# A change to a kernel

A Trainium2 kernel in Tile. Each change is traced through the code before it is run; then its result is given, and at the end why.

## The inputs

From the reference program:

~~~python
D_MODEL = 1024
BATCH = 1
SEQ = 256
DEPTH = 1
DEC_BATCH = 1
DEC_SEQ = 2048
PAST_LEN = 128
GRID_W = 64
WIN_ROWS = 8
WIN_COLS = 16
NA_HEADS = 8
NA_HEAD_DIM = D_MODEL // 16
NA_WIDTH = NA_HEADS * NA_HEAD_DIM
F_GROUPS = 8
F_GROUP_DIM = D_MODEL // 16
F_WIDTH = F_GROUPS * F_GROUP_DIM
MIX_WIDTH = NA_WIDTH + F_WIDTH
IN_WIDTH = 4 * NA_WIDTH + 2 * F_WIDTH
Q_BLOCK_COLS = 16
N_COL_BLOCKS = GRID_W // Q_BLOCK_COLS
K_SLAB_COLS = 2 * Q_BLOCK_COLS
RMS_EPS = 1e-6
NEG_INF = -1e30
kernel_name = 'hybrid_na_fourier_encoder'
_drawn_inputs = setup_inputs
def setup_inputs(seed: int = 0) -> dict:
    key = jax.random.key(seed)
    ks = jax.random.split(key, 12)
    f32 = jnp.float32
    nrm = lambda k, shp: jax.random.normal(k, shp, f32)
    return {
        'x_prompt': nrm(ks[0], (BATCH, SEQ, D_MODEL)),
        'x_sample': nrm(ks[1], (DEC_BATCH, DEC_SEQ, D_MODEL)),
        'w_in': nrm(ks[2], (DEPTH, D_MODEL, IN_WIDTH)) * D_MODEL ** -0.5,
        'rpb': nrm(ks[3], (DEPTH, NA_HEADS, 2 * WIN_ROWS - 1, 2 * WIN_COLS - 1)) * 0.5,
        'w_fourier': nrm(ks[4], (DEPTH, F_WIDTH, F_WIDTH)) * F_WIDTH ** -0.5,
        'b_fourier': nrm(ks[5], (DEPTH, F_WIDTH)) * 0.01,
        'g_pre': 1.0 + 0.1 * nrm(ks[6], (DEPTH, D_MODEL)),
        'g_na': 1.0 + 0.1 * nrm(ks[7], (DEPTH, NA_WIDTH)),
        'g_f': 1.0 + 0.1 * nrm(ks[8], (DEPTH, F_WIDTH)),
        'w_out': nrm(ks[9], (DEPTH, MIX_WIDTH, D_MODEL)) * MIX_WIDTH ** -0.5,
        'g_post': 1.0 + 0.1 * nrm(ks[10], (DEPTH, D_MODEL)),
    }
def setup_inputs(seed=0):
    import zlib
    import numpy as np
    out = dict(_drawn_inputs(seed))
    spreads = {}
    factors = {'b_fourier': 7.811}
    for name, (base, spread) in spreads.items():
        noise = np.random.default_rng([zlib.crc32(name.encode()), seed]).standard_normal(out[name].shape)
        drawn = base * np.exp(spread * noise) if base else spread * noise
        out[name] = __import__('jax').numpy.asarray(drawn.astype(out[name].dtype))
    for name, factor in factors.items():
        out[name] = (out[name] * factor).astype(out[name].dtype)
    return out
~~~

## The kernel

This version passes the check below.

~~~python
from collections import deque
from contextlib import ExitStack
import numpy as np
import concourse.bacc as bacc
import concourse.bass as bass
import concourse.tile as tile
from concourse import mybir
from concourse.bass_utils import run_bass_kernel_spmd
F32 = mybir.dt.float32
F32R = mybir.dt.float32r
I32 = mybir.dt.int32
AF = mybir.ActivationFunctionType
ALU = mybir.AluOpType
PSUM = bass.MemoryType.PSUM
DRAM = bass.MemoryType.DRAM
TP, TS = 256, 2048
T = TP + TS
D = 1024
KC = 8
NA = 512
EPS = 1e-6
BIG = 1e30
NCOL = 1154
NG = 9
ORDER = [0, 1, 8, 2, 3, 4, 5, 6, 7]
LAG = 3
FS = 9
FN = 5
YB = 3
FR = 4
AS = 12
AR = 14
WS0 = 1
WB = 2
EB = 4
MEND = 108
MAN = {mybir.EngineType.Activation, mybir.EngineType.DVE, mybir.EngineType.Pool, mybir.EngineType.SP}
def constants():
    c = {}
    c["ident"] = np.eye(128, dtype=np.float32)
    n1 = np.arange(128)
    f1 = np.zeros((128, 128))
    for k1 in range(64):
        f1[:, 2 * k1] = np.cos(2 * np.pi * ((k1 * n1) % 128) / 128)
        f1[:, 2 * k1 + 1] = np.sin(2 * np.pi * ((k1 * n1) % 128) / 128) if k1 else (-1.0) ** n1
    c["f1"] = f1
    nrm = 1.0 / np.sqrt(2048 * 64)
    n2 = np.arange(16)
    d = np.zeros((128, 16, 128))
    for g in range(16):
        for kl in range(4):
            k1 = 4 * g + kl
            for k2 in range(16):
                if k1:
                    k = k1 + 128 * k2
                elif k2 < 8:
                    k = 128 * k2
                else:
                    k = 64 + 128 * (k2 - 8)
                co = np.cos(2 * np.pi * ((n2 * k) % 2048) / 2048) * nrm
                si = np.sin(2 * np.pi * ((n2 * k) % 2048) / 2048) * nrm
                ca = k2 * 4 + kl
                cb = 64 + ca
                r0 = (kl * 2) * 16 + n2
                r1 = (kl * 2 + 1) * 16 + n2
                if k1:
                    d[r0, g, ca] = co
                    d[r1, g, ca] = -si
                    d[r0, g, cb] = si
                    d[r1, g, cb] = co
                else:
                    r = r0 if k2 < 8 else r1
                    d[r, g, ca] = co
                    d[r, g, cb] = si
    c["d2"] = d
    dn = np.zeros((128, 2))
    dn[:16, 0] = ((-1.0) ** n2) * nrm
    c["dnyq"] = dn
    n = np.arange(256)[:, None]
    k = np.arange(129)[None, :]
    ang = 2 * np.pi * ((n * k) % 256) / 256
    f256 = np.concatenate([np.cos(ang), np.sin(ang)], axis=1) / np.sqrt(256 * 64)
    c["f256"] = f256.reshape(2, 128, 258).transpose(1, 0, 2)
    j = np.arange(64)
    a64 = 2 * np.pi * ((j[:, None] * j[None, :]) % 64) / 64
    cs = np.zeros((128, 2, 128))
    for b in range(2):
        s = slice(64 * b, 64 * b + 64)
        cs[s, 0, s] = np.cos(a64)
        cs[s, 1, s] = np.sin(a64)
    c["cs"] = cs
    cm = np.zeros((128, 2, 40))
    for p in range(128):
        cc = 31 - p % 32
        for b in range(2):
            qc = 32 * b + cc
            ws = min(max(qc - 8, 0), 48)
            kc = 24 * b + np.arange(40)
            cm[p, b] = np.where((kc >= ws) & (kc < ws + 16), 0.0, BIG)
    c["cmask"] = cm.reshape(128, 80)
    rm = np.zeros((128, 11))
    for p in range(128):
        rr = p // 32
        i = np.arange(11)
        rm[p] = np.where((i - rr >= 0) & (i - rr < 8), 0.0, BIG)
    c["rmask"] = rm
    return {k: np.ascontiguousarray(v.astype(np.float32)) for k, v in c.items()}
def layout(inp):
    a = {}
    x = np.concatenate([inp["x_prompt"].reshape(TP, D), inp["x_sample"].reshape(TS, D)], 0)
    a["xn"] = x
    a["xt"] = x.reshape(18, 128, KC, 128).transpose(0, 3, 2, 1)
    w = inp["w_in"][0].reshape(KC, 128, 6, 512)
    q, k, v, za, u, zf = [w[:, :, i] for i in range(6)]
    a["wvu"] = np.stack([m[:, :, h * 256:(h + 1) * 256].reshape(2, 4, 128, 256).transpose(0, 2, 1, 3)
                         for m in (v, u) for h in range(2)])
    a["wz"] = np.stack([m[:, :, h * 128:(h + 1) * 128].transpose(1, 0, 2) for m in (zf, za, k, q) for h in range(4)])
    rpb = inp["rpb"][0]
    rp = np.zeros((4, 8, 12, 79), rpb.dtype)
    for rr in range(4):
        rp[rr, :, :, 24:55] = rpb[:, 3 - rr:15 - rr, :]
    a["rp"] = rp.reshape(4, 96, 79)
    a["wf"] = inp["w_fourier"][0].reshape(4, 128, 512).transpose(1, 0, 2)
    a["bf"] = inp["b_fourier"][0].reshape(4, 128).T
    a["gpre"] = inp["g_pre"][0].reshape(KC, 128).T
    a["gmix"] = np.concatenate([inp["g_na"][0], inp["g_f"][0]]).reshape(8, 128).T
    a["wo"] = inp["w_out"][0].reshape(2, 4, 128, D)
    a["gpost"] = inp["g_post"][0].reshape(1, D)
    return {k: np.ascontiguousarray(v) for k, v in a.items()}
def pbc(ap, n=128):
    return bass.AP(tensor=ap.tensor, offset=ap.offset, ap=[[0, n]] + [list(d) for d in ap.ap[1:]])
def newton(nc, y, s, t):
    if y.shape[-1] == 1:
        nc.vector.scalar_tensor_tensor(out=t, in0=y, scalar=s, in1=y, op0=ALU.mult, op1=ALU.mult)
    else:
        nc.vector.tensor_tensor(out=t, in0=y, in1=y, op=ALU.mult)
        nc.vector.tensor_tensor(out=t, in0=t, in1=s, op=ALU.mult)
    nc.vector.tensor_scalar(t, t, -0.5, 1.5, ALU.mult, ALU.add)
def rsqrt_act(nc, pool, dst, ssum, n, scale):
    s = pool.tile([128, n], F32, tag="rs", name="rs")
    nc.vector.tensor_scalar(s, ssum, scale, EPS, ALU.mult, ALU.add)
    y = pool.tile([128, n], F32, tag="ry", name="ry")
    nc.scalar.activation(y, s, AF.Sqrt)
    nc.vector.reciprocal(y, y)
    t = pool.tile([128, n], F32, tag="rt", name="rt")
    newton(nc, y, s, t)
    nc.vector.tensor_tensor(out=dst, in0=y, in1=t, op=ALU.mult)
def rsqrt_dve(nc, pool, dst, ssum, n, scale):
    s = pool.tile([128, n], F32, tag="ds", name="ds")
    nc.vector.tensor_scalar(s, ssum, scale, EPS, ALU.mult, ALU.add)
    i = pool.tile([128, n], I32, tag="di", name="di")
    nc.vector.tensor_scalar(i, s.bitcast(I32), 1, None, ALU.logical_shift_right)
    nc.vector.tensor_scalar(i, i, -1, 0x5F3759DF, ALU.mult, ALU.add)
    y = i.bitcast(F32)
    t = pool.tile([128, n], F32, tag="dt", name="dt")
    for k in range(3):
        newton(nc, y, s, t)
        o = dst if k == 2 else pool.tile([128, n], F32, tag="dy%d" % k, name="dy")
        nc.vector.tensor_tensor(out=o, in0=y, in1=t, op=ALU.mult)
        y = o
def mm3(nc, out, lh, ll, rh, rl, first, last):
    nc.tensor.matmul(out, lh, rh, start=first, stop=False)
    nc.tensor.matmul(out, lh, rl, start=False, stop=False)
    nc.tensor.matmul(out, ll, rh, start=False, stop=last)
def build(tc, A, O):
    nc = tc.nc
    es = ExitStack()
    es.enter_context(tc.manual_schedule(engines={mybir.EngineType.PE}))
    cst = es.enter_context(tc.tile_pool(name="cst", bufs=1))
    dr = es.enter_context(tc.tile_pool(name="dr", bufs=1, space=DRAM))
    qD = dr.tile([4, 2, 64, 2, T], F32, name="qD")
    kD = dr.tile([4, 2, 64, 2, T], F32, name="kD")
    vD = dr.tile([2, 36, 32, 512], F32, name="vD")
    zD = dr.tile([2, 512, T], F32, name="zD")
    ZD = dr.tile([128, 16, 512], F32, name="ZD")
    uD = dr.tile([TP, 512], F32, name="uD")
    invD = dr.tile([1, T], F32, name="invD")
    sD = dr.tile([1, T], F32, name="sD")
    oD = dr.tile([T, D], F32, name="oD")
    yD = dr.tile([2, 4, 128, T], F32, name="yD")
    woD = dr.tile([2, 2, 4, 128, D], F32, name="woD")
    ident = cst.tile([128, 128], F32, name="ident")
    ones = cst.tile([128, 1], F32, name="ones")
    nc.vector.memset(ones, 1.0)
    gpre = cst.tile([128, KC], F32, name="gpre")
    gpq = cst.tile([128, KC], F32, name="gpq")
    gmix = cst.tile([128, KC], F32, name="gmix")
    bfs = cst.tile([128, 4], F32, name="bfs")
    invt = cst.tile([128, 18], F32, name="invt")
    invu = cst.tile([128, 16], F32, name="invu")
    invf = cst.tile([128, 18], F32, name="invf")
    inva = cst.tile([128, 18], F32, name="inva")
    dnyq = cst.tile([128, 2], F32, name="dnyq")
    cm = cst.tile([128, 2, 40], F32, name="cm")
    rmask = cst.tile([128, 11], F32, name="rmask")
    pf = ExitStack()
    gp = pf.enter_context(tc.tile_pool(name="gp", bufs=NG))
    ph = ExitStack()
    st = ph.enter_context(tc.tile_pool(name="st", bufs=2))
    hp = ph.enter_context(tc.tile_pool(name="hp", bufs=1))
    ps = ph.enter_context(tc.tile_pool(name="psA", bufs=5, space=PSUM))
    hH = hp.tile([128, KC, T], F32R, name="hH")
    hL = hp.tile([128, KC, T], F32R, name="hL")
    inv_bc = hp.tile([128, T], F32, name="inv_bc")
    def gt(shape, dtype, name):
        return gp.tile(shape, dtype, tag="g", name=name)
    def load(shape, src, name):
        t = gt(shape, F32, name)
        nc.sync.dma_start(t, src)
        return t
    def split(raw, shape, g, eng):
        eng.tensor_tensor(out=raw, in0=raw, in1=g.unsqueeze(2).to_broadcast(shape), op=ALU.mult)
        wh = gt(shape, F32R, "wh")
        nc.scalar.copy(wh, raw)
        wl = gt(shape, F32R, "wl")
        nc.vector.tensor_tensor(out=wl, in0=raw, in1=wh.bitcast(F32), op=ALU.subtract)
        return wh, wl
    WS = [128, 4, 256]
    def load_vu(i):
        return [load(WS, A["wvu"][i, j], "wr") for j in range(2)]
    def split_vu(raws, eng):
        return [split(raws[j], WS, gpre[:, 4 * j:4 * j + 4], eng) for j in range(2)]
    def xload(c):
        return load([128, KC, 128], A["xt"][c], "xr")
    raws = [load(WS, A["wvu"][0, 0], "wr")]
    nc.sync.dma_start(gpre, A["gpre"])
    xs = [xload(0)]
    raws.append(load(WS, A["wvu"][0, 1], "wr"))
    xs.append(xload(1))
    w = []
    for j in range(2):
        wh = gt(WS, F32R, "wh")
        wl = gt(WS, F32R, "wl")
        w.append((wh, wl))
    def split0(j):
        wh, wl = w[j]
        for k in range(4):
            g = gpre[:, 4 * j + k:4 * j + k + 1]
            nc.scalar.activation(wh[:, k], raws[j][:, k], AF.Copy, scale=g)
            nc.vector.scalar_tensor_tensor(out=wl[:, k], in0=raws[j][:, k], scalar=g, in1=wh[:, k].bitcast(F32),
                                           op0=ALU.mult, op1=ALU.subtract)
    split0(0)
    def proj_tok(out, cols, w):
        for k in range(KC):
            wh, wl = w[k // 4]
            mm3(nc, out, hH[:, k, cols], hL[:, k, cols], wh[:, k % 4, :], wl[:, k % 4, :], k == 0, k == KC - 1)
    def v_mm(t, w):
        p = ps.tile([128, 256], F32, tag="mm", name="pv")
        proj_tok(p, slice(t * 128, t * 128 + 128), w)
        return p
    def v_out(t, half, p):
        o = st.tile([128, 512], F32, tag="f", name="vo", bufs=3)
        nc.scalar.activation(o[:, :256], p, AF.Copy, scale=invt[:, t:t + 1])
        for r in range(2):
            nc.sync.dma_start(vD[:, 2 * t + r, :, half * 256:half * 256 + 256], o[64 * r:64 * r + 64, :256])
    f1 = st.tile([128, 128], F32, name="f1", bufs=1)
    f1h = st.tile([128, 128], F32R, name="f1h", bufs=1)
    f1l = st.tile([128, 128], F32R, name="f1l", bufs=1)
    for c in range(18):
        cs = slice(c * 128, c * 128 + 128)
        xr = xs[c]
        nc.scalar.copy(hH[:, :, cs], xr)
        (nc.gpsimd if c % 2 else nc.vector).tensor_tensor(out=hL[:, :, cs], in0=xr, in1=hH[:, :, cs].bitcast(F32),
                                                          op=ALU.subtract)
        if c == 0:
            split0(1)
        if True:
            nc.scalar.activation(xr, xr, AF.Square)
        else:
            nc.gpsimd.tensor_tensor(out=xr, in0=xr, in1=xr, op=ALU.mult)
        sq = st.tile([128, 128], F32, tag="sq", name="sq")
        nc.vector.tensor_reduce(out=sq, in_=xr.rearrange("p k t -> p t k"), axis=mybir.AxisListType.X, op=ALU.add)
        if c < 16:
            xs.append(xload(c + 2))
        if c == 16:
            raws = load_vu(1)
        vp = v_mm(c, w)
        if c % 2 == 0:
            psq, vp0 = sq, vp
        else:
            pst = ps.tile([128, 2], F32, tag="st", name="pst", bufs=1)
            nc.tensor.matmul(pst[:, 0:1], psq, ones, start=True, stop=True)
            nc.tensor.matmul(pst[:, 1:2], sq, ones, start=True, stop=True)
            rsqrt_act(nc, st, invt[:, c - 1:c + 1], pst, 2, 1.0 / D)
            v_out(c - 1, 0, vp0)
            v_out(c, 0, vp)
        if c == 7:
            for t, n in ((ident, "ident"), (gmix, "gmix"), (bfs, "bf"), (dnyq, "dnyq"), (rmask, "rmask"), (f1, "f1")):
                nc.sync.dma_start(t, A[n])
            nc.sync.dma_start(cm, A["cmask"].rearrange("p (b x) -> p b x", b=2))
            nc.vector.tensor_scalar(gpq, gpre, -0.125, None, ALU.mult)
            nc.scalar.copy(f1h, f1)
            nc.vector.tensor_tensor(out=f1l, in0=f1, in1=f1h.bitcast(F32), op=ALU.subtract)
    nc.sync.dma_start(invD.rearrange("o (t p) -> p (o t)", p=128), invt)
    nc.sync.dma_start(invu, invD[0:1, TP:].rearrange("o (p n) -> p (o n)", n=16))
    nc.sync.dma_start(inv_bc, pbc(invD[0:1, :]))
    w = split_vu(raws, nc.gpsimd)
    raws = load_vu(2)
    for t in range(18):
        v_out(t, 1, v_mm(t, w))
    pend = []
    def u_stage1(n2, half, uh, ul):
        pz = ps.tile([128, 256], F32, tag="pz", name="pz", bufs=2)
        mm3(nc, pz, f1h, f1l, uh[:, :256], ul[:, :256], True, True)
        z = st.tile([128, 512], F32, tag="f", name="z", bufs=3)
        nc.vector.tensor_copy(z[:, :256], pz)
        nc.sync.dma_start(ZD[:, n2, half * 256:half * 256 + 256], z[:, :256])
    BS = [128, KC, 128]
    for half in range(2):
        w = split_vu(raws, nc.gpsimd)
        if half == 0:
            raws = load_vu(3)
        hs = slice(half * 256, half * 256 + 256)
        for t in range(2):
            p = ps.tile([128, 256], F32, tag="mm", name="pu")
            proj_tok(p, slice(t * 128, t * 128 + 128), w)
            o = st.tile([128, 512], F32, tag="f", name="uo", bufs=3)
            nc.scalar.activation(o[:, :256], p, AF.Copy, scale=invt[:, t:t + 1])
            nc.sync.dma_start(uD[t * 128:t * 128 + 128, hs], o[:, :256])
        for n2 in range(16):
            p = ps.tile([128, 256], F32, tag="mm", name="pu")
            proj_tok(p, slice(TP + n2, T, 16), w)
            uf = st.tile([128, 512], F32, tag="f", name="uf", bufs=3)
            nc.scalar.activation(uf[:, :256], p, AF.Copy, scale=invu[:, n2:n2 + 1])
            uh = st.tile([128, 512], F32R, tag="fh", name="uh", bufs=2)
            nc.scalar.copy(uh[:, :256], uf[:, :256])
            ul = st.tile([128, 256], F32R, tag="ul", name="ul", bufs=1)
            nc.vector.tensor_tensor(out=ul, in0=uf[:, :256], in1=uh[:, :256].bitcast(F32), op=ALU.subtract)
            if pend:
                u_stage1(*pend.pop())
            pend.append((n2, half, uh, ul))
        if half == 1:
            nraw = load(BS, A["wz"][0], "wr")
            nw = split(nraw, BS, gpre, nc.gpsimd)
    u_stage1(*pend.pop())
    CH = [slice(0, 256)] + [slice(TP + 512 * i, TP + 512 * i + 512) for i in range(4)]
    for b in range(16):
        kind, blk = divmod(b, 4)
        wh, wl = nw
        if b < 15:
            nw = split(load(BS, A["wz"][b + 1], "wr"), BS, gpq if b + 1 >= 12 else gpre, nc.gpsimd)
        hf, c = divmod(b // 2, 4)
        if b % 2 == 0:
            wraw = load([128, D], A["wo"][hf, c], "wr")
        else:
            g = gmix[:, hf * 4 + c:hf * 4 + c + 1]
            oh = gt([128, D], F32R, "wh")
            nc.scalar.activation(oh, wraw, AF.Copy, scale=g)
            ol = gt([128, D], F32R, "wl")
            nc.vector.scalar_tensor_tensor(out=ol, in0=wraw, scalar=g, in1=oh.bitcast(F32), op0=ALU.mult,
                                           op1=ALU.subtract)
            nc.sync.dma_start(woD[hf, 0, c], oh.bitcast(F32))
            nc.sync.dma_start(woD[hf, 1, c], ol.bitcast(F32))
        rows = slice(blk * 128, blk * 128 + 128)
        for cs in CH:
            n = cs.stop - cs.start
            p = ps.tile([128, 512], F32, tag="mm", name="pz")
            for k in range(KC):
                mm3(nc, p[:, :n], wh[:, k, :], wl[:, k, :], hH[:, k, cs], hL[:, k, cs], k == 0, k == KC - 1)
            f = st.tile([128, 512], F32, tag="f", name="f", bufs=3)
            if kind < 3:
                nc.vector.tensor_tensor(out=f[:, :n], in0=p[:, :n], in1=inv_bc[:, cs], op=ALU.mult)
            else:
                nat = lambda a, i: a.rearrange("p (a r b c) -> p a r b c", r=4, b=2, c=32)[:, :, :, i, :]
                for i in range(2):
                    nc.vector.tensor_tensor(
                        out=f[:, :n].rearrange("p (a b r c) -> p a b r c", b=2, r=4, c=32)[:, :, i, :, ::-1],
                        in0=nat(p[:, :n], i), in1=nat(inv_bc[:, cs], i), op=ALU.mult)
            if kind < 2:
                nc.scalar.activation(f[:, :n], f[:, :n], AF.Silu)
                nc.sync.dma_start(zD[kind, rows, cs], f[:, :n])
            else:
                dst = kD if kind == 2 else qD
                fh = st.tile([128, 512], F32R, tag="fh", name="fh", bufs=2)
                nc.scalar.copy(fh[:, :n], f[:, :n])
                nc.gpsimd.tensor_tensor(out=f[:, :n].bitcast(F32R), in0=f[:, :n], in1=fh[:, :n].bitcast(F32),
                                        op=ALU.subtract)
                for i, src in enumerate((fh[:, :n].bitcast(F32), f[:, :n])):
                    nc.sync.dma_start(dst[blk, i, :, :, cs].rearrange("d h t -> h d t"), src)
    def load_z(gq):
        r = []
        for j in range(2):
            z = gt([128, 2, 512], F32, "zg")
            for i in range(2):
                g8 = (gq * 4 + 2 * j + i) * 8
                nc.sync.dma_start(z[:, i, :], ZD[g8:g8 + 8].rearrange("o n c -> (o n) c"))
            r += [z[:, 0, :], z[:, 1, :]]
        return r
    def load_d(j):
        return load([128, 8, 128], A["d2"][:, 8 * j:8 * j + 8, :], "d2")
    zgs = [load_z(0)]
    d2 = [load_d(0)]
    zgs.append(load_z(1))
    d2.append(load_d(1))
    ph.close()
    kp0 = es.enter_context(tc.tile_pool(name="kp0", bufs=1, side="right"))
    tp = es.enter_context(tc.tile_pool(name="tp", bufs=1, side="right"))
    jl = es.enter_context(tc.tile_pool(name="jl", bufs=3, side="right"))
    pq_ = ExitStack()
    sqp = pq_.enter_context(tc.tile_pool(name="sqp", bufs=1, side="right"))
    sqs = sqp.tile([128, T], F32, name="sqs")
    ab = pf.enter_context(tc.tile_pool(name="ab", bufs=1))
    pss = es.enter_context(tc.tile_pool(name="psS", bufs=2, space=PSUM))
    ptb = [pss.tile([128, 512], F32, name=f"ptb{i}", bufs=1) for i in range(2)]
    for x in ptb:
        nc.vector.memset(x, 0.0)
    p2 = ExitStack()
    ps = p2.enter_context(tc.tile_pool(name="psF", bufs=3, space=PSUM))
    pg = ExitStack()
    sm = pg.enter_context(tc.tile_pool(name="smF", bufs=1))
    f256 = sm.tile([128, 2, 258], F32, name="f256")
    nc.sync.dma_start(f256, A["f256"])
    up = sm.tile([128, 2, 512], F32, name="up")
    nc.sync.dma_start(up, uD.rearrange("(t p) c -> p t c", p=128))
    cs2 = sm.tile([128, 2, 128], F32, name="cs2")
    nc.sync.dma_start(cs2, A["cs"])
    wf = sm.tile([128, 4, 512], F32, name="wf")
    nc.sync.dma_start(wf, A["wf"])
    AB = []
    for c in range(4):
        th = ab.tile([128, 2, NCOL], F32R, name=f"abh{c}")
        tl = ab.tile([128, 2, NCOL], F32R, name=f"abl{c}")
        AB.append((th, tl))
    def split_ps(dh, dl, src):
        nc.scalar.copy(dh, src)
        nc.vector.tensor_tensor(out=dl, in0=src, in1=dh.bitcast(F32), op=ALU.subtract)
    def stage2(gq, zg, c):
        th, tl = AB[c]
        p = ps.tile([128, 4, 128], F32, tag="b", name="pab")
        for g in range(4):
            nc.tensor.matmul(p[:, g, :], zg[g][:, c * 128:c * 128 + 128], d2[gq // 2][:, (gq % 2) * 4 + g, :],
                             start=True, stop=True)
        for m in range(2):
            src = p[:, :, m * 64:m * 64 + 64].rearrange("p g (k l) -> p g k l", l=4)
            v = lambda a: a[:, m, :1024].rearrange("p (k q g l) -> p q g k l", k=16, q=4, g=4)[:, gq]
            split_ps(v(th), v(tl), src)
        if gq == 0:
            p = ps.tile([128, 2], F32, tag="a", name="pny")
            nc.tensor.matmul(p, zg[0][:, c * 128:c * 128 + 128], dnyq, start=True, stop=True)
            split_ps(th[:, :, 1024:1025], tl[:, :, 1024:1025], p.unsqueeze(2))
        if gq == 2:
            p = ps.tile([128, 2, 129], F32, tag="a", name="pup")
            for t in range(2):
                nc.tensor.matmul(p.rearrange("p m n -> p (m n)"), up[:, t, c * 128:c * 128 + 128], f256[:, t, :],
                                 start=t == 0, stop=t == 1)
            split_ps(th[:, :, 1025:1154], tl[:, :, 1025:1154], p)
    PQ = []
    def pq(m):
        th, tl = [], []
        for c in range(4):
            if c % 2 == 0:
                h = gt([128, 2, 512], F32R, "pqh")
                l = gt([128, 2, 512], F32R, "pql")
            p = ps.tile([128, 512], F32, tag="a", name="ppq")
            nc.tensor.matmul(p, cs2[:, m, :], wf[:, c, :], start=True, stop=True)
            split_ps(h[:, c % 2, :], l[:, c % 2, :], p)
            th.append(h[:, c % 2, :])
            tl.append(l[:, c % 2, :])
        PQ.append((th, tl))
    for gq in range(4):
        for c in range(4):
            stage2(gq, zgs[gq], c)
        if gq < 2:
            zgs.append(load_z(gq + 2))
        if gq == 2:
            pq(0)
    pq(1)
    pg.close()
    p2.close()
    pss = es.enter_context(tc.tile_pool(name="psS2", bufs=2, space=PSUM))
    ps = pf.enter_context(tc.tile_pool(name="psY", bufs=2, space=PSUM))
    def load_k(pool, pr, nq=4):
        kk, jobs = [], []
        n = 2 * T // nq
        for i in range(2):
            t = pool.tile([128, 2, T], F32R, tag="k%d" % i, name="kt")
            kk.append(t.rearrange("p h (r c) -> p h r c", c=64))
            for q in range(nq):
                src = kD[pr, i].rearrange("d h t -> d (h t)")[:, q * n:q * n + n]
                src = bass.AP(tensor=src.tensor, offset=src.offset, ap=[[0, 2]] + [list(x) for x in src.ap])
                dst = t.rearrange("p h t -> p (h t)")[:, q * n:q * n + n].bitcast(F32)
                jobs.append((dst, src))
        return kk, jobs
    def load_t(pr):
        tt = tp.tile([128, 2, 2, 480], F32, tag="tt", name="tt")
        jobs = []
        R = A["rp"]
        for b in range(2):
            for rr in range(4):
                src = bass.AP(tensor=R.tensor, offset=R.offset + (rr * 96 + pr * 24) * 79 + (8 if b == 0 else 0),
                              ap=[[1, 32], [79, 24], [1, 40]])
                jobs.append((tt[32 * rr:32 * rr + 32, b].rearrange("p h (i x) -> p (h i) x", x=40), src))
        return tt, jobs
    def mask_t(tt, b, h):
        v = tt[:, b, h].rearrange("p (i x) -> p i x", x=40)
        nc.gpsimd.tensor_tensor(out=v, in0=cm[:, b].unsqueeze(1).to_broadcast([128, 12, 40]), in1=v,
                                op=ALU.subtract)
    def mask_i(ti, tt, b, h):
        nc.gpsimd.tensor_tensor(out=ti[:, b, h].rearrange("p (i x) -> p i x", x=40),
                                in0=tt[:, b, h, :440].rearrange("p (i x) -> p i x", x=40),
                                in1=rmask.unsqueeze(2).to_broadcast([128, 11, 40]), op=ALU.add)
    vmain = {}
    def get_v(pr, key):
        if (pr, key) not in vmain:
            t = jl.tile([128, 2, 128], F32, tag="vm", name="vm", bufs=6)
            blk = key % 9
            nc.sync.dma_start(t, vD[:, 4 * blk:4 * blk + 4, :, pr * 128:pr * 128 + 128]
                              .rearrange("b r c e -> (r c) b e"))
            vmain[pr, key] = t
        return vmain[pr, key]
    def units_of(pr):
        units = []
        for rb in ORDER:
            if rb == 0:
                g = dict(k0=0, nr=4, t0=4, blks=[0])
            elif rb == 1:
                g = dict(k0=4, nr=8, t0=4, blks=[1, 2])
            elif rb == 8:
                g = dict(k0=28, nr=8, t0=0, blks=[7 + 9, 8 + 9])
            else:
                g = dict(k0=4 * rb - 4, nr=11, t0=0, blks=[rb - 1, rb, rb + 1])
            g["rb"] = rb
            g["pr"] = pr
            for b in range(2):
                for h in range(2):
                    units.append((g, b, h))
        return units
    def prep(g):
        rb, pr = g["rb"], g["pr"]
        cs = slice(pr * 128, pr * 128 + 128)
        ts = slice(rb * 256, rb * 256 + 256)
        q = jl.tile([128, 2, 256], F32R, tag="q", name="q", bufs=3)
        nc.sync.dma_start(q.bitcast(F32), qD[pr, :, :, :, ts].rearrange("i d h t -> (i d) h t"))
        g["q"] = q
        g["v"] = [get_v(pr, x) for x in g["blks"]]
        ve = jl.tile([88, 2, 128], F32, tag="ve", name="ve", bufs=3)
        for b in range(2):
            c0 = 0 if b == 0 else 24
            nc.sync.dma_start(ve[:8 * g["nr"], b, :], vD[1 - b, g["k0"]:g["k0"] + g["nr"], c0:c0 + 8, cs])
        g["ve"] = ve
        za = jl.tile([128, 256], F32, tag="za", name="za", bufs=3)
        nc.sync.dma_start(za, zD[1, cs, ts])
        g["za"] = za
    U = [units_of(pr) for pr in range(4)]
    knext, jobs = load_k(kp0, 0, 2)
    for d, x in jobs:
        nc.sync.dma_start(d, x)
    ttn, jobs = load_t(0)
    tin = tp.tile([128, 2, 2, 440], F32, tag="ti", name="ti")
    for d, x in jobs:
        nc.sync.dma_start(d, x)
    for b in range(2):
        for h in range(2):
            mask_t(ttn, b, h)
            mask_i(tin, ttn, b, h)
    prep(U[0][0][0])
    prep(U[0][4][0])
    pg = ExitStack()
    sm = pg.enter_context(tc.tile_pool(name="smY", bufs=2))
    sqy = pq_.enter_context(tc.tile_pool(name="sqy", bufs=1, side="right"))
    m0 = sm.tile([128, 1], F32, name="m0", bufs=1)
    for e in range(4):
        Y = sqy.tile([128, T], F32, tag="Y", name="Y", bufs=1)
        for ti in range(3):
            n = 386 if ti == 2 else 384
            cs = slice(384 * ti, 384 * ti + n)
            p1 = ps.tile([128, 512], F32, tag="a", name="py1")
            p2 = ps.tile([128, 512], F32, tag="b", name="py2")
            es_ = slice(e * 128, e * 128 + 128)
            for m, p in ((0, p1), (1, p2)):
                for c in range(4):
                    mm3(nc, p[:, :n], PQ[m][0][c][:, es_], PQ[m][1][c][:, es_],
                        AB[c][0][:, m, cs], AB[c][1][:, m, cs], c == 0, c == 3)
            t1 = sm.tile([128, 386], F32, tag="t1", name="t1", bufs=3)
            nc.scalar.activation(t1[:, :n], p1[:, :n], AF.Identity, bias=bfs[:, e:e + 1])
            if e == 0 and ti == 0:
                nc.scalar.activation(m0, t1[:, 0:1], AF.Exp, scale=0.0)
            def comb(out, sl, op, view=None):
                a, b = t1[:, sl], p2[:, sl]
                if view is not None:
                    a, b = view(a), view(b)
                nc.vector.tensor_tensor(out=out, in0=a, in1=b, op=op)
            nk = 4 if ti == 2 else 6
            k20 = 6 * ti
            v3 = lambda a: a.rearrange("p (k l) -> p k l", l=64)
            l0 = 1 if ti else 0
            Y3 = Y[:, TP:].rearrange("p (k l) -> p k l", l=128)
            comb(Y3[:, k20:k20 + nk, l0:64], slice(0, nk * 64), ALU.subtract, lambda a: v3(a)[:, :, l0:64])
            kend = 15 - k20 - nk
            comb(Y3[:, 15 - k20:kend if kend >= 0 else None:-1, 127:64:-1], slice(0, nk * 64), ALU.add,
                 lambda a: v3(a)[:, :, 1:64])
            Yt = Y[:, TP:].rearrange("p (k l) -> p k l", l=64)
            col = lambda a: a.rearrange("p (k l) -> p k l", l=64)[:, :, 0:1]
            if ti == 0:
                comb(Yt[:, 30:20:-2, 0:1], slice(64, 384), ALU.add, col)
            elif ti == 1:
                comb(Yt[:, 12:16:2, 0:1], slice(0, 128), ALU.subtract, col)
                comb(Yt[:, 20:16:-2, 0:1], slice(0, 128), ALU.add, col)
                comb(Yt[:, 1:9:2, 0:1], slice(128, 384), ALU.subtract, col)
                comb(Yt[:, 31:23:-2, 0:1], slice(128, 384), ALU.add, col)
            else:
                comb(Yt[:, 9:17:2, 0:1], slice(0, 256), ALU.subtract, col)
                comb(Yt[:, 23:15:-2, 0:1], slice(0, 256), ALU.add, col)
                comb(Y[:, TP + 1024:TP + 1025], slice(256, 257), ALU.subtract)
                comb(Y[:, 0:129], slice(257, 386), ALU.subtract)
                comb(Y[:, 255:128:-1], slice(258, 385), ALU.add)
        nc.sync.dma_start(yD[1, e], Y)
        for i in range(3):
            ts = slice(i * 768, i * 768 + 768)
            if e == 0:
                nc.scalar.activation(sqs[:, ts], Y[:, ts], AF.Square)
            elif e < 3:
                sq = sm.tile([128, 768], F32, tag="sqf", name="sqf", bufs=2)
                nc.scalar.activation(sq, Y[:, ts], AF.Square)
                nc.gpsimd.tensor_tensor(out=sqs[:, ts], in0=sqs[:, ts], in1=sq, op=ALU.add)
    pg.close()
    pf.close()
    ET = mybir.EngineType
    order = ExitStack()
    order.enter_context(tc.manual_schedule(engines=MAN))
    pt = ExitStack()
    jp = pt.enter_context(tc.tile_pool(name="jp", bufs=2))
    sm = pt.enter_context(tc.tile_pool(name="smA", bufs=2))
    ps = pt.enter_context(tc.tile_pool(name="psT", bufs=1, space=PSUM))
    ysq = sm.tile([128, T], F32, name="ysq", bufs=1)
    wo1 = sm.tile([128, 2, 4, D], F32R, name="wo1", bufs=1)
    gpb = sm.tile([128, D], F32, name="gpb", bufs=1)
    def f_norm(j):
        if j == 0:
            fn.append(ps.tile([128, 128], F32, tag="pv", name="pna", bufs=2))
        for t in range(6 * j, 6 * j + 6):
            for x, y in enumerate((sqs, Y)):
                nc.tensor.matmul(fn[0][:, t:t + 1], y[:, t * 128:t * 128 + 128], ones, start=x == 0, stop=x == 1)
        if j == 2:
            rsq_ops(invf, fn[0][:, :18], 18, 1.0 / 512, None)
    tiles = [{"t": t, "half": 1} for t in range(18)]
    tiles += [{"t": 2 * rb + j, "half": 0} for rb in ORDER for j in range(2)]
    for a, b in zip(tiles, tiles[1:]):
        a["next"], b["prev"] = b, a
    def ys_load(d):
        t, half = d["t"], d["half"]
        ts = slice(t * 128, t * 128 + 128)
        n = 4 if half else 3
        d["raw"] = sm.tile([128, 4, 128], F32, tag="yr", name="yr")
        nc.sync.dma_start(d["raw"][:, :n], yD[half, :n, :, ts].rearrange("c p t -> p c t"))
        if half:
            d["z"] = sm.tile([128, 4, 128], F32, tag="yz", name="yz", bufs=1)
            nc.sync.dma_start(d["z"], zD[0, :, ts].rearrange("(c p) t -> p c t", p=128))
    def ys_mul(d):
        if d["half"]:
            nc.gpsimd.tensor_tensor(out=d["raw"], in0=d["raw"], in1=d["z"], op=ALU.mult)
    def ys_split(d):
        n = 4 if d["half"] else 3
        h = sm.tile([128, 4, 128], F32R, tag="yh", name="yh")
        l = sm.tile([128, 4, 128], F32R, tag="yl", name="yl")
        d["h"], d["l"] = h, l
        nc.scalar.copy(h[:, :n], d["raw"][:, :n])
        nc.vector.tensor_tensor(out=l[:, :n], in0=d["raw"][:, :n], in1=h[:, :n].bitcast(F32), op=ALU.subtract)
        if "last" in d:
            ys_last(d)
    def ys_last(d):
        h, l, src = d["h"], d["l"], d["last"]
        nc.scalar.copy(h[:, 3], src)
        nc.vector.tensor_tensor(out=l[:, 3], in0=src, in1=h[:, 3].bitcast(F32), op=ALU.subtract)
    def ox_load(d):
        t = d["t"]
        tr = slice(t * 128, t * 128 + 128)
        d["of"] = sm.tile([128, D], F32, tag="of", name="of2")
        nc.sync.dma_start(d["of"], oD[tr, :])
        d["xt"] = sm.tile([128, D], F32, tag="xt", name="xt")
        nc.sync.dma_start(d["xt"], A["xn"][tr, :])
    def f_evac(d, n, p):
        t = d["t"]
        if n == 0:
            d["o"] = sm.tile([128, D], F32, tag="xt", name="ofs")
        o = d["o"]
        ns = slice(n * 512, n * 512 + 512)
        if n:
            nc.scalar.activation(o[:, ns], p, AF.Copy, scale=invf[:, t:t + 1])
            nc.sync.dma_start(oD[t * 128:t * 128 + 128, :], o)
        else:
            nc.vector.tensor_scalar(o[:, ns], p, invf[:, t:t + 1], None, ALU.mult)
    def a_norm(rb):
        p = ps.tile([128, 128], F32, tag="pv", name="pna", bufs=2)
        for j in range(2):
            t = 2 * rb + j
            nc.tensor.matmul(p[:, j:j + 1], ysq[:, t * 128:t * 128 + 128], ones, start=True, stop=True)
        rsq_ops(inva[:, 2 * rb:2 * rb + 2], p[:, :2], 2, 1.0 / 512, None)
        dq.append(lambda: normed.add(rb))
    def a_evac(d, n, p):
        t = d["t"]
        tr = slice(t * 128, t * 128 + 128)
        if n == 0:
            d["sa"] = sm.tile([128, 4], F32, tag="sa", name="sa")
        of, xt, sa = d["of"], d["xt"], d["sa"]
        ns = slice(n * 512, n * 512 + 512)
        nc.vector.scalar_tensor_tensor(out=of[:, ns], in0=p, scalar=inva[:, t:t + 1], in1=of[:, ns],
                                       op0=ALU.mult, op1=ALU.add)
        jk = sm.tile([128, 512], F32, tag="jk", name="jk", bufs=1)
        nc.scalar.activation(jk, of[:, ns], AF.Square, accum_out=sa[:, n:n + 1])
        nc.gpsimd.tensor_tensor(out=of[:, ns], in0=of[:, ns], in1=gpb[:, ns], op=ALU.mult)
        if n == 0:
            d["open"] = True
            dq.append(lambda: nc.vector.tensor_scalar(sa[:, 2:3], sa[:, 0:1], 1.0 / D, EPS, ALU.mult, ALU.add))
        else:
            rsq_ops(sa[:, 3:4], sa[:, 1:2], 1, 1.0 / D, sa[:, 2:3])
            for x in range(2):
                dq.append(lambda x=x: a_out(d, x))
    def a_out(d, x):
        t = d["t"]
        tr = slice(t * 128, t * 128 + 128)
        of, xt, sa = d["of"], d["xt"], d["sa"]
        ns = slice(512 * x, 512 * x + 512)
        if True:
            nc.vector.scalar_tensor_tensor(out=xt[:, ns], in0=of[:, ns], scalar=sa[:, 3:4], in1=xt[:, ns],
                                           op0=ALU.mult, op1=ALU.add)
            nc.sync.dma_start(O["yo"][tr, ns], xt[:, ns])
        if x:
            del d["open"]
    fq = deque((d, n) for d in tiles for n in range(2))
    cur = []
    dq = deque()
    normed = set()
    fn = []
    an = []
    def dstep(k=2):
        while k and dq:
            dq.popleft()()
            k -= 1
    def rsq_ops(dst, ssum, n, scale, add):
        V = nc.vector
        c = {}
        def first():
            c["s"] = sm.tile([128, n], F32, tag="ds%d" % n, name="ds")
            c["i"] = sm.tile([128, n], I32, tag="di%d" % n, name="di")
            c["t"] = sm.tile([128, n], F32, tag="dt%d" % n, name="dt")
            c["y"] = c["i"].bitcast(F32)
            if n == 1:
                V.scalar_tensor_tensor(out=c["s"], in0=ssum, scalar=scale, in1=add, op0=ALU.mult, op1=ALU.add)
            else:
                V.tensor_scalar(c["s"], ssum, scale, EPS, ALU.mult, ALU.add)
        def half_step(k):
            y, s, t = c["y"], c["s"], c["t"]
            if k == 0:
                if n == 1:
                    V.scalar_tensor_tensor(out=t, in0=y, scalar=s, in1=y, op0=ALU.mult, op1=ALU.mult)
                else:
                    V.tensor_tensor(out=t, in0=y, in1=y, op=ALU.mult)
            elif k == 1:
                V.tensor_tensor(out=t, in0=t, in1=s, op=ALU.mult)
            elif k == 2:
                V.tensor_scalar(t, t, -0.5, 1.5, ALU.mult, ALU.add)
            else:
                o = dst if k == 4 else sm.tile([128, n], F32, tag="dy%d" % n, name="dy")
                V.tensor_tensor(out=o, in0=y, in1=t, op=ALU.mult)
                c["y"] = o
        if n == 1:
            dq.append(first)
        else:
            first()
        dq.append(lambda: V.tensor_scalar(c["i"], c["s"].bitcast(I32), 1, None, ALU.logical_shift_right))
        dq.append(lambda: V.tensor_scalar(c["i"], c["i"], -1, 0x5F3759DF, ALU.mult, ALU.add))
        for r in range(3):
            for k in (0, 2, 3 + (r == 2)) if n == 1 else (0, 1, 2, 3 + (r == 2)):
                dq.append(lambda k=k: half_step(k))
    def fill(k):
        while k > 0:
            if not cur:
                if not fq:
                    return
                d, n = fq[0]
                if n == 0 and not d["half"] and "last" not in d:
                    return
                fq.popleft()
                e = d.get("next")
                if n == 0 and e:
                    ys_mul(e)
                    if "next" in e:
                        ys_load(e["next"])
                elif e:
                    ys_split(e)
                    dstep()
                    if not e["half"]:
                        while "open" in d["prev"]:
                            dstep()
                        ox_load(e)
                cur.append([d, n, 0, ps.tile([128, 512], F32, tag="po", name="po", bufs=2)])
            d, n, j, p = cur[0]
            half, t = d["half"], d["t"]
            ns = slice(n * 512, n * 512 + 512)
            c, x = divmod(j, 3)
            wh, wl = WO[half]
            lh = d["l"] if x == 2 else d["h"]
            rh = wl if x == 1 else wh
            nc.tensor.matmul(p, lh[:, c], rh[:, c, ns], start=j == 0, stop=j == 11)
            k -= 1
            cur[0][2] += 1
            if j == 11:
                cur.pop()
                while not half and t // 2 not in normed:
                    dstep()
                (f_evac if half else a_evac)(d, n, p)
    cnt = [0]
    def scores(u):
        g, b, h = u["g"], u["b"], u["h"]
        nr = g["nr"]
        n = nr * 40
        kh, kl = KK[u["pr"]]
        s = pss.tile([128, 440], F32, tag="s", name="s", bufs=2)
        ql = g["q"][:, h, 128 * b:128 * b + 128]
        ks = (slice(None), h, slice(g["k0"], g["k0"] + nr), slice(24 * b, 24 * b + 40))
        nc.tensor.matmul(s[:, :n], ql, kh[ks], start=True, stop=False)
        nc.tensor.matmul(s[:, :n], ql, kl[ks], start=False, stop=True)
        w = jp.tile([128, 440], F32, tag="w", name="w", bufs=WB)
        m = jp.tile([128, 4], F32, tag="m", name="m", bufs=4)
        tv = TI[u["pr"]][:, b, h, :] if nr == 11 else TT[u["pr"]][:, b, h, g["t0"] * 40:g["t0"] * 40 + n]
        nc.vector.tensor_tensor_reduce(out=w[:, :n], in0=s[:, :n], in1=tv, scale=1.0, scalar=3.0e38,
                                       op0=ALU.add, op1=ALU.min, accum_out=m[:, 0:1])
        dstep()
        nc.scalar.activation(w[:, :n], w[:, :n], AF.Exp, bias=m[:, 0:1], scale=-1.0, accum_out=m[:, 1:2])
        u["w"], u["m"] = w, m
    def soft(u):
        w, m, nr = u["w"], u["m"], u["g"]["nr"]
        n = nr * 40
        nc.vector.reciprocal(m[:, 2:3], m[:, 1:2])
        dstep()
        e = jp.tile([128, 440], F32, tag="e", name="e", bufs=EB)
        w3 = w[:, :n].rearrange("p (i x) -> p i x", x=40)
        nm = nr * 32
        x0, xe = (0, 32) if u["b"] == 0 else (8, 0)
        nc.gpsimd.tensor_scalar(e[:, :nm].rearrange("p (i x) -> p i x", x=32), w3[:, :, x0:x0 + 32],
                                m[:, 2:3], 1.0, ALU.mult, ALU.mult)
        nc.gpsimd.tensor_scalar(e[:, nm:n].rearrange("p (i x) -> p i x", x=8), w3[:, :, xe:xe + 8],
                                m[:, 2:3], 1.0, ALU.mult, ALU.mult)
        u["e"] = e
    def chunks(g):
        nr = g["nr"]
        res = []
        for j, v in enumerate(g["v"]):
            res.append((128 * j, min(128, nr * 32 - 128 * j), v))
        res.append((nr * 32, nr * 8, g["ve"]))
        return res
    def transp(u):
        p = ptb[cnt[0] % 2]
        ch = chunks(u["g"])
        for j, (c0, nk, v) in enumerate(ch):
            nc.tensor.transpose(p[:nk, j * 128:j * 128 + 128], u["e"][:, c0:c0 + nk], ident)
        o = jp.tile([128, 512], F32, tag="pt", name="pt", bufs=4)
        n = len(ch) * 128
        if cnt[0] % 2 or (u["pr"] == 3 and cnt[0] % 8):
            nc.scalar.copy(o[:, :n], p[:, :n])
        else:
            nc.vector.tensor_copy(o[:, :n], p[:, :n])
        dstep()
        cnt[0] += 1
        u["pt"] = o
    def pv(u0, u1):
        g, b, pr = u1["g"], u1["b"], u1["pr"]
        p = ps.tile([128, 128], F32, tag="pv", name="pv", bufs=2)
        ch = chunks(g)
        for j, (c0, nk, v) in enumerate(ch):
            for h, u in ((0, u0), (1, u1)):
                hs = slice(64 * h, 64 * h + 64)
                nc.tensor.matmul(p[hs, :], v[:nk, b, hs], u["pt"][:nk, j * 128:j * 128 + 128],
                                 start=j == 0, stop=j == len(ch) - 1)
        rb = g["rb"]
        r3 = lambda a: a.rearrange("p (r c) -> p r c", c=64)[:, :, 32 * b:32 * b + 32]
        ts = slice(rb * 256, rb * 256 + 256)
        p3 = p.rearrange("p (r c) -> p r c", c=32)[:, :, ::-1]
        if b == 0:
            g["y"] = jp.tile([128, 256], F32, tag="y", name="y", bufs=YB)
        nc.vector.tensor_tensor(out=r3(g["y"]), in0=p3, in1=r3(g["za"]), op=ALU.mult)
        dstep()
        if pr == 0:
            nc.scalar.activation(r3(ysq[:, ts]), p3, AF.Square)
        else:
            sq = jp.tile([128, 4, 32], F32, tag="sqa", name="sqa", bufs=2)
            nc.scalar.activation(sq, p3, AF.Square)
            nc.gpsimd.tensor_tensor(out=r3(ysq[:, ts]), in0=r3(ysq[:, ts]), in1=sq, op=ALU.add)
        if b == 1:
            if pr < 3:
                nc.sync.dma_start(yD[0, pr, :, ts], g["y"])
            else:
                for d in tiles[18:]:
                    if d["t"] // 2 == rb:
                        d["last"] = g["y"][:, (d["t"] % 2) * 128:(d["t"] % 2) * 128 + 128]
                        if "h" in d:
                            ys_last(d)
                an.append(rb)
    UU = [dict(pr=pr, g=g, b=b, h=h) for pr in range(4) for g, b, h in U[pr]]
    NU = len(UU) // 4
    WO = {1: (wo1[:, 0], wo1[:, 1])}
    KK = {0: knext}
    TT, TI = {0: ttn}, {0: tin}
    jobs, tjobs = [], []
    for s in range(len(UU) + LAG + 2):
        pr, i = divmod(s, NU)
        if s < len(UU):
            u = UU[s]
            if s + 8 < len(UU) and u["b"] == 0 and u["h"] == 0:
                prep(UU[s + 8]["g"])
        if pr < 3:
            if i == (9 if pr == 0 else 4):
                if pr == 0:
                    pq_.close()
                    kp1 = pt.enter_context(tc.tile_pool(name="kp1", bufs=1, side="right"))
                KK[pr + 1], jobs = load_k(kp0 if pr % 2 else kp1, pr + 1, 8)
            if jobs and (i % 2 == 1 or pr == 0 and i in (10, 12)):
                nc.sync.dma_start(*jobs.pop(0))
            if i == 13:
                TT[pr + 1], tjobs = load_t(pr + 1)
            if tjobs and i % 2 == 0:
                nc.sync.dma_start(*tjobs.pop(0))
        if pr == 0 and WS0 <= i < WS0 + 4:
            for x in range(2):
                nc.sync.dma_start(wo1[:, x, i - WS0].bitcast(F32), woD[1, x, i - WS0])
        if s == 0:
            ys_load(tiles[0])
        if s == FS - 2:
            ys_mul(tiles[0])
            ys_load(tiles[1])
        if s == FS - 1:
            ys_split(tiles[0])
        if s == MEND:
            order.close()
        if s == 3 * NU:
            kt = [kp0.tile([128, 2, T], F32R, tag="k%d" % x, name="kt") for x in range(2)]
            WO[0] = [k.rearrange("p h t -> p (h t)")[:, :4 * D].rearrange("p (c n) -> p c n", c=4) for k in kt]
            nc.sync.dma_start(gpb, pbc(A["gpost"]))
        if pr == 3 and i < 4:
            for x in range(2):
                nc.sync.dma_start(WO[0][x][:, i].bitcast(F32), woD[0, x, i])
        if s < len(UU):
            scores(u)
        if 0 < s <= len(UU):
            soft(UU[s - 1])
        if pr == 0 and FN - 4 <= i < FN - 1:
            ts = slice((i + 4 - FN) * 768, (i + 5 - FN) * 768)
            nc.scalar.activation(Y[:, ts], Y[:, ts], AF.Square)
        if pr == 0 and FN <= i < FN + 3:
            f_norm(i - FN)
        if an:
            a_norm(an.pop())
        if s >= FS:
            fill(FR if s < 3 * NU + AS else AR)
        j = s - LAG
        if 0 <= j < len(UU):
            transp(UU[j])
        j = s - LAG - 1
        if 0 <= j < len(UU) and UU[j]["h"] == 1:
            pv(UU[j - 1], UU[j])
        if s == FS:
            dstep(99)
        if pr < 3 and 31 <= i < 35:
            mask_t(TT[pr + 1], (i - 31) // 2, (i - 31) % 2)
        if 0 < pr < 4 and i in (2, 4, 6, 8):
            if i == 2:
                TI[pr] = tp.tile([128, 2, 2, 440], F32, tag="ti", name="ti")
            x = i // 2 - 1
            mask_i(TI[pr], TT[pr], x // 2, x % 2)
    if an:
        a_norm(an.pop())
    while fq or cur:
        fill(12)
    dstep(99)
    pt.close()
    es.close()
def kernel(**inputs):
    arrays = {**layout({k: np.asarray(v) for k, v in inputs.items()}), **constants()}
    nc = bacc.Bacc("TRN2", target_bir_lowering=False, num_devices=1)
    A = {k: nc.dram_tensor(k, v.shape, mybir.dt.from_np(v.dtype), kind="ExternalInput").ap()
         for k, v in arrays.items()}
    O = {"yo": nc.dram_tensor("yo", (T, D), F32, kind="ExternalOutput").ap()}
    with tile.TileContext(nc) as tc:
        build(tc, A, O)
    r = run_bass_kernel_spmd(nc, [arrays], core_ids=[0])
    y = np.asarray(r.results[0]["yo"])
    return y[:TP].reshape(1, TP, D), y[TP:].reshape(1, TS, D)
~~~

## The check

Each version is built for the chip and then run in the instruction-level simulator with its race detector on. The run must end, and the outputs must be finite and agree with the reference within bounds. A version can fail by a data race, a semaphore race, a deadlock, NaN or inf, wrong values, a read of memory that it has not written, or a refusal by the build. The simulator fills memory that was never written with NaN and refuses most reads of bytes that still belong to an earlier tile. Tile gives a tile its slot at its first write; tiles of one tag take their slots in the order in which the code first writes them, while other ready work may be reordered; a deadlock over slots is found when the kernel is built.

## Change 1, to the kernel above

~~~diff
--- before.py
+++ after.py
@@ -25,13 +25,14 @@
 ORDER = [0, 1, 8, 2, 3, 4, 5, 6, 7]
 LAG = 3
 FS = 9
-FN = 5
+FN = 9
 YB = 3
 FR = 4
 AS = 12
 AR = 14
 WS0 = 1
-WB = 2
+PB = 3
+WB = 3
 EB = 4
 MEND = 108
 MAN = {mybir.EngineType.Activation, mybir.EngineType.DVE, mybir.EngineType.Pool, mybir.EngineType.SP}
@@ -629,8 +630,7 @@
         if j == 0:
             fn.append(ps.tile([128, 128], F32, tag="pv", name="pna", bufs=2))
         for t in range(6 * j, 6 * j + 6):
-            for x, y in enumerate((sqs, Y)):
-                nc.tensor.matmul(fn[0][:, t:t + 1], y[:, t * 128:t * 128 + 128], ones, start=x == 0, stop=x == 1)
+            nc.tensor.matmul(fn[0][:, t:t + 1], sqs[:, t * 128:t * 128 + 128], ones, start=True, stop=True)
         if j == 2:
             rsq_ops(invf, fn[0][:, :18], 18, 1.0 / 512, None)
     tiles = [{"t": t, "half": 1} for t in range(18)]
@@ -845,7 +845,7 @@
         ch = chunks(u["g"])
         for j, (c0, nk, v) in enumerate(ch):
             nc.tensor.transpose(p[:nk, j * 128:j * 128 + 128], u["e"][:, c0:c0 + nk], ident)
-        o = jp.tile([128, 512], F32, tag="pt", name="pt", bufs=4)
+        o = jp.tile([128, 512], F32, tag="pt", name="pt", bufs=PB)
         n = len(ch) * 128
         if cnt[0] % 2 or (u["pr"] == 3 and cnt[0] % 8):
             nc.scalar.copy(o[:, :n], p[:, :n])
@@ -900,12 +900,12 @@
             if s + 8 < len(UU) and u["b"] == 0 and u["h"] == 0:
                 prep(UU[s + 8]["g"])
         if pr < 3:
-            if i == (9 if pr == 0 else 4):
+            if i == (FN + 3 if pr == 0 else 4):
                 if pr == 0:
                     pq_.close()
                     kp1 = pt.enter_context(tc.tile_pool(name="kp1", bufs=1, side="right"))
                 KK[pr + 1], jobs = load_k(kp0 if pr % 2 else kp1, pr + 1, 8)
-            if jobs and (i % 2 == 1 or pr == 0 and i in (10, 12)):
+            if jobs and (i % 2 == 1 or pr == 0 and i > 20):
                 nc.sync.dma_start(*jobs.pop(0))
             if i == 13:
                 TT[pr + 1], tjobs = load_t(pr + 1)
@@ -919,8 +919,6 @@
         if s == FS - 2:
             ys_mul(tiles[0])
             ys_load(tiles[1])
-        if s == FS - 1:
-            ys_split(tiles[0])
         if s == MEND:
             order.close()
         if s == 3 * NU:
@@ -934,9 +932,14 @@
             scores(u)
         if 0 < s <= len(UU):
             soft(UU[s - 1])
+        if s == FS - 1:
+            ys_split(tiles[0])
         if pr == 0 and FN - 4 <= i < FN - 1:
             ts = slice((i + 4 - FN) * 768, (i + 5 - FN) * 768)
             nc.scalar.activation(Y[:, ts], Y[:, ts], AF.Square)
+        if pr == 0 and FN - 3 <= i < FN:
+            ts = slice((i + 3 - FN) * 768, (i + 4 - FN) * 768)
+            nc.vector.tensor_tensor(out=sqs[:, ts], in0=sqs[:, ts], in1=Y[:, ts], op=ALU.add)
         if pr == 0 and FN <= i < FN + 3:
             f_norm(i - FN)
         if an:
@@ -949,7 +952,7 @@
         j = s - LAG - 1
         if 0 <= j < len(UU) and UU[j]["h"] == 1:
             pv(UU[j - 1], UU[j])
-        if s == FS:
+        if s == FN + 3:
             dstep(99)
         if pr < 3 and 31 <= i < 35:
             mask_t(TT[pr + 1], (i - 31) // 2, (i - 31) % 2)
~~~

### Trace

1. The hunks in order.
- Constants: `FN` 5 to 9, new `PB = 3`, `WB` 2 to 3. `FS` stays 9 and `FR` stays 4.
- `f_norm`: one matmul per column from `sqs` with `start=True, stop=True`; `Y` is no longer an operand. Touches PSUM tag `pv`.
- `transp`: tag `pt` goes from 4 buffers to `PB`, that is 3.
- K load for pair 1: the opening of `kp1` and `pq_.close()` move from i = 9 to `FN + 3` = 12; the extra job slots become `i > 20`.
- `ys_split(tiles[0])` moves behind `scores` and `soft` of s = 8.
- New VectorE adds of `Y` into `sqs` at `FN - 3 <= i < FN`.
- `dstep(99)` moves from s = `FS` = 9 to s = `FN + 3` = 12.

2. Squares and adds. With `FN` = 9, the Square of `Y` runs at i = 5, 6, 7 on slices (i-5)*768: 0..768, 768..1536, 1536..2304. The add runs at i = 6, 7, 8 on slices (i-6)*768. Slice 0 is squared at 5 and added at 6, and slice 2 is squared at 7 and added at 8. `sqs` already holds e = 0, 1, 2 from ScalarE and Pool. Each `sqs` column block is therefore complete before `f_norm(0)` at i = 9. Both add inputs are F32 SBUF tiles starting at partition 0, so no quadrant mismatch arises. The cross-engine order comes from the tile dependencies, which are drawn in program order: writer first, reader after.

3. Does the single-matmul form still give the full sum? Formerly the PE added `sqs` and squared `Y` in PSUM. Now the add happens in SBUF and one matmul against `ones` sums the partitions. `start=True` on each of 18 disjoint columns clears bits and not data, as the Trainium skill states on its PSUM page, and nothing accumulates afterwards. The values agree.

4. Three `pt` slots. At step s, `transp` handles unit s-3, then `pv` fires if unit s-4 has h = 1 and reads units s-5 and s-4. At s = 5: transp of unit 2, pv of units 0 and 1; live tiles 0, 1, 2. At s = 6: unit 3 takes a slot freed by that `pv`, and the PE queue holds the `pv` matmuls ahead of the transposes. At s = 7: unit 4 is the third live tile beside 2 and 3, then `pv` reads 2 and 3. The peak is 3, equal to `PB`. No slot cycle. `WB` = 3 only loosens `w`. In bytes per partition, `w` adds about 1.8 KiB and `pt` gives back 2 KiB, so space does not grow.

5. PSUM tag `pv`, 2 buffers. `fn[0]` is first written at s = 9, after the `pv` tiles of s = 5 and s = 7. The `pv` of s = 9 takes the other slot and is evacuated in that same step. At s = 11, `f_norm(2)` finishes `fn[0]` and `first()` reads it at once, since n = 18 takes `else: first()`. The `pv` of s = 11 comes after that and needs only the slot of s = 9. No wait closes a cycle.

6. Closing `pq_` at i = 12. The last readers of `sqs` are the matmuls of `f_norm(2)` at i = 11, and `Y` was last read by the add at i = 8. Both precede `pq_.close()` in the code. Jobs for pair 1: 2 tiles times 8 = 16. They go at i = 13, 15, 17, 19 (4) and then at i = 21 to 32 (12), sixteen in all, before `scores` reads `KK[1]` at s = 36. Complete.

7. `ys_split(tiles[0])` at s = 8 still comes before the first `fill` at s = 9, and after `ys_mul` at s = 7. `d["h"]` and `d["l"]` exist for the first matmul.

8. `dstep(99)` and the reader of `invf`. Question: is `invf` written before `f_evac` reads it? The only writer of `invf` is the last half step of `rsq_ops(invf, fn[0][:, :18], 18, 1.0 / 512, None)`, called in `f_norm` at j = 2, now i = 11. That call issues `first()` directly and appends to `dq` the shift, the multiply-add and 3 rounds of 4 half steps: 14 closures. The write of `invf` is the fourteenth.

9. The trips of `fill` by hand, `FR` = 4. At s = 9: `fq` gives (tiles[0], 0), `cur` opens, matmuls j = 0..3. At s = 10: j = 4..7. At s = 11: j = 8, 9, 10, 11. At j = 11 comes `cur.pop()`, then `while not half and ...` is skipped because half = 1, then `f_evac(d, 0, p)`. Its n = 0 branch issues `nc.vector.tensor_scalar(o[:, ns], p, invf[:, t:t + 1], None, ALU.mult)` with t = 0.

10. Where does `dq` stand at that moment? Within s = 11 the order is `scores` (one `dstep`), `soft` (one `dstep`), `f_norm(2)`, then `fill`. The two `dstep` calls precede the append. Inside this `fill`, `dstep` is reached only when an n = 1 entry is popped or when `not half`; neither happens for j = 8..11. So none of the 14 closures has been issued. `transp` and `pv` of s = 11 issue four, and `dstep(99)` comes at the end of s = 12. The read of `invf[:, 0:1]` stands ahead of its first write in the code.

11. Can a dependency or the scheduler repair that? Dependencies follow trace order, so the later write becomes a write-after-read against this read. DVE is also in `MAN`, held in hand order until s = 108. `invf` comes from pool `cst` and no memset or DMA fills it. In the former timing `f_norm(2)` sat at i = 7 and `dstep(99)` at s = 9, two steps ahead of the same read at s = 11. The second evacuation is at s = 14, after the flush, so only the n = 0 half of tile 0 is hit.

12. Weighing. The squares, `pt` slots, `pv` slots, K load and space close. The `invf` read at s = 11 is certain on every schedule: the tile has neither a written byte nor, by the rule of slots at first write, a slot of its own. It should be reported as a read of unwritten memory; NaN in rows 0..127 of `oD` would be its consequence, met later. The forecast is a failure by reading memory never written.

Verdict before the run: it reads memory that it has not written, or goes out of bounds (chance of passing: 3 in 100).

### Result

The version read memory that it had not written, or went out of bounds.

~~~text
RuntimeError: Attempt to read data for sbuf tensor invf_82 (id: 14) accessed memory that's uninitialized
~~~

## Trying a fix

Steps 8 to 11 of the trace already found this fault: `invf` in the message is the operand of `f_evac` at s = 11, and the moved `dstep(99)` set it off. A repair must issue all 14 closures between `f_norm(2)` and that step's `fill`; flushing there leaves `FS` and every matmul trip alone.

~~~diff
--- before.py
+++ after.py
@@ -945,4 +945,6 @@
         if an:
             a_norm(an.pop())
+        if s == FN + 2:
+            dstep(99)
         if s >= FS:
             fill(FR if s < 3 * NU + AS else AR)
@@ -953,6 +955,4 @@
         if 0 <= j < len(UU) and UU[j]["h"] == 1:
             pv(UU[j - 1], UU[j])
-        if s == FN + 3:
-            dstep(99)
         if pr < 3 and 31 <= i < 35:
             mask_t(TT[pr + 1], (i - 31) // 2, (i - 31) % 2)
~~~

At s = 11 `f_norm(2)` appends 14 closures and `dstep(99)` issues them all, so the write of `invf` stands ahead of `f_evac` in the code and in VectorE's hand order. VectorE waits only for `f_norm` matmuls already queued on PE, and the closures need no `pv` slot, so no wait cycle is added. Space is unchanged. The remaining risk is a second fault hidden by the early stop, in the three `pt` slots or the later `kp1` load; both counts close. Chance of passing: 88 in 100.

The patched version passed the check.

The run confirms that flushing `dq` ahead of `fill` removes the failure; the patched version was not run on a chip. It cures the fault and keeps `FN`, `PB`, `WB` and the adds. It gives up spreading the 14 closures over later steps. "A repair must issue all 14 closures between" is too strong: by the code, `FS = 11` puts the first evacuation at s = 13, after the old flush (not run). Nor did "the moved `dstep(99)`" set the fault off by itself: `FN` = 9 with `FS` kept at 9 did, since a flush left at s = 9 would come before `f_norm(2)` appends the closures at s = 11.

## Why change 1 failed

The rule that decides the case is that a dependency follows trace order: a write that stands later in the code cannot feed an earlier read, and VectorE is in manual order until `MEND`. Before the change, `f_norm(2)` ran at s = 7, and the ordinary `dstep` calls had issued all 14 closures by `soft` of s = 9, two steps ahead of the first evacuation; `dstep(99)` at the end of that step found the list empty.

A chip would be harmed, by the code: half of tile 0 would be scaled by stale SBUF bytes and stored to `oD`, later added into the output (not run).

The trace in hindsight. The forecast was right, by the true cause. Steps 8 to 11 decided it, and they hold.

One figure is off. Step 4 says "`w` adds about 1.8 KiB"; 440 F32 are 1760 bytes, about 1.72 KiB, so the net is still a saving against the 2048 bytes of `pt`.

The other counts hold on recount: three live `pt` tiles, 16 K jobs, the second evacuation at s = 14. The pass of the patched version, with the same `FN`, `PB`, `WB` and `sqs` adds, fits the closing of those doubts in the simulator. The trace named no second fault, and the run showed none.

To carry over. When a producer queues its work in a deferred list and its start is moved later, count the queued steps to the real write and find the first reader's step, including the flush between them.
